# A change to a kernel

A Trainium2 kernel in Tile. Each change is traced through the code before it is run; then its result is given, and at the end why.

## The inputs

From the reference program:

~~~python
D_MODEL = 1024
BATCH = 1
SEQ = 512
DEPTH = 1
CHUNK = 64
N_META = 16
HEAD_DIM = 64
D_RW = D_MODEL // 2
H_RW = D_RW // HEAD_DIM
D_FX = D_MODEL // 2
H_FX = D_FX // HEAD_DIM
LORA_W = 64
LORA_A = 64
LORA_G = 128
D_FF = 4 * D_MODEL
QBLK = 128
C_RW = 3 * D_RW + LORA_W + LORA_A + LORA_G
C_FX = 3 * D_FX + H_FX
C_GATE = 2 * D_MODEL
C_IN = C_RW + C_FX + C_GATE
NORM_EPS = 1e-6
GN_EPS = 64e-5
DECAY_OFFSET = 0.5
kernel_name = "rwkv7_fox_gated_hybrid_trunk"
_drawn_inputs = setup_inputs
def setup_inputs(seed: int = 0) -> dict:
    key = jax.random.key(seed)
    ks = jax.random.split(key, 26)
    nrm = lambda k, shape, s: jax.random.normal(k, shape, jnp.float32) * s
    L = DEPTH
    return {
        "x": nrm(ks[0], (BATCH, SEQ, D_MODEL), 1.0),
        "meta": nrm(ks[1], (N_META, D_MODEL), 1.0),
        "norm_mix": 1.0 + nrm(ks[2], (L, D_MODEL), 0.02),
        "w_in": nrm(ks[3], (L, D_MODEL, C_IN), D_MODEL ** -0.5),
        "b_gate": nrm(ks[4], (L, C_GATE), 0.1),
        "b_f": 1.0 + nrm(ks[5], (L, H_FX), 0.5),
        "tm_mu": jax.random.uniform(ks[6], (L, C_RW), jnp.float32),
        "w0": jax.random.uniform(ks[7], (L, D_RW), jnp.float32, -4.0, 1.0),
        "w_lora_up": nrm(ks[8], (L, LORA_W, D_RW), LORA_W ** -0.5),
        "a0": nrm(ks[9], (L, D_RW), 0.1),
        "a_lora_up": nrm(ks[10], (L, LORA_A, D_RW), LORA_A ** -0.5),
        "g_lora_up": nrm(ks[11], (L, LORA_G, D_RW), LORA_G ** -0.5),
        "k_k": 0.85 + nrm(ks[12], (L, D_RW), 0.05),
        "k_a": 1.0 + nrm(ks[13], (L, D_RW), 0.05),
        "r_k": nrm(ks[14], (L, H_RW, HEAD_DIM), 0.1),
        "lnx_g": 1.0 + nrm(ks[15], (L, D_RW), 0.02),
        "lnx_b": nrm(ks[16], (L, D_RW), 0.02),
        "q_gain": 1.0 + nrm(ks[17], (L, HEAD_DIM), 0.02),
        "k_gain": 1.0 + nrm(ks[18], (L, HEAD_DIM), 0.02),
        "w_out_rw": nrm(ks[19], (L, D_RW, D_MODEL), D_RW ** -0.5),
        "w_out_fx": nrm(ks[20], (L, D_FX, D_MODEL), D_FX ** -0.5),
        "w_o": nrm(ks[21], (L, D_MODEL, D_MODEL), D_MODEL ** -0.5),
        "norm_mlp": 1.0 + nrm(ks[22], (L, D_MODEL), 0.02),
        "w_up": nrm(ks[23], (L, D_MODEL, D_FF), D_MODEL ** -0.5),
        "w_down": nrm(ks[24], (L, D_FF, D_MODEL), D_FF ** -0.5),
    }
def setup_inputs(seed=0):
    import zlib
    import numpy as np
    out = dict(_drawn_inputs(seed))
    spreads = {}
    factors = {'norm_mix': 3.954,
     'b_gate': 3.612,
     'a0': 4.921,
     'k_k': 64.0,
     'k_a': 3.592,
     'lnx_g': 186.686,
     'lnx_b': 196.254,
     'q_gain': 38.164,
     'k_gain': 38.022,
     'norm_mlp': 12.945}
    for name, (base, spread) in spreads.items():
        noise = np.random.default_rng([zlib.crc32(name.encode()), seed]).standard_normal(out[name].shape)
        drawn = base * np.exp(spread * noise) if base else spread * noise
        out[name] = __import__('jax').numpy.asarray(drawn.astype(out[name].dtype))
    for name, factor in factors.items():
        out[name] = (out[name] * factor).astype(out[name].dtype)
    return out
~~~

## The kernel

This version passes the check below.

~~~python
import math
from contextlib import ExitStack
import concourse.bass as bass
import concourse.tile as tile
from concourse import mybir
from concourse._compat import with_exitstack
F32 = mybir.dt.float32
F32R = mybir.dt.float32r
BF16 = mybir.dt.bfloat16
I32 = mybir.dt.int32
AF = mybir.ActivationFunctionType
ALU = mybir.AluOpType
AX = mybir.AxisListType
PSUM = bass.MemoryType.PSUM
DRAM = bass.MemoryType.DRAM
T = 528
NM = 16
S = 512
TP = 576
PADT = TP - T
NCH = 9
NBG = 7
HOLD = [None]*16
GB = 2
HT = T // 2
KB = 8
CDEC = math.exp(-0.5)
C_MU = 0
C_W0 = 14
C_A0 = 18
C_KK = 22
C_KA = 26
C_RK = 30
C_LG = 34
C_LB = 38
C_QG = 42
C_KG = 43
C_BG = 44
C_BF = 60
C_GN = 61
N_PAR = 69
B_LORA = 0
B_GD = 1
B_FL = 2
B_PAIR = 3
B_GATE = 3 + 24
def bc(ap, dim, n):
    shape = list(ap.shape)
    shape.insert(dim, n)
    return ap.unsqueeze(dim).to_broadcast(shape)
@with_exitstack
def kernel_body(ctx, tc, ht, x, win, par, cst, gain, lora, wout, wo, wup, wdn, out, dbg=None):
    nc = tc.nc
    dbg = dbg or {}
    mm = nc.tensor.matmul
    act = nc.scalar.activation
    V, G, A = nc.vector, nc.gpsimd, nc.scalar
    def dump(name, ap):
        if name in dbg:
            nc.sync.dma_start(dbg[name], ap)
    cp = ctx.enter_context(tc.tile_pool(name="cp", bufs=1))
    wp = ctx.enter_context(tc.tile_pool(name="wp", bufs=2))
    dr = ctx.enter_context(tc.tile_pool(name="dr", bufs=1, space=DRAM))
    xs = []
    cs = cp.tile([128, 4, 128], F32, name="cs")
    pr = cp.tile([128, N_PAR], F32, name="pr")
    ident, ones_blk, tmask, cmask = (cs[:, i, :] for i in range(4))
    pr1 = cp.tile([128, 14], F32, name="pr1")
    prh = cp.tile([128, 4, 4], F32, name="prh")
    qg8 = cp.tile([128, 1], F32, name="qg8")
    eps = cp.tile([128, 1], F32, name="eps")
    smask = cp.tile([128, NCH, 64], BF16, name="smask")
    def rsqrt(x, pool, tag, shape, iters=3):
        y = pool.tile(shape, F32, name=tag + "y", tag=tag + "y")
        w = pool.tile(shape, F32, name=tag + "w", tag=tag + "w")
        V.tensor_scalar(y.bitcast(I32), x.bitcast(I32), -0.5, float(0x5F3759DF), ALU.mult, ALU.add)
        c = 1.0
        for _ in range(iters):
            V.tensor_tensor(w, x, y, ALU.mult)
            V.tensor_tensor(w, w, y, ALU.mult)
            V.scalar_tensor_tensor(y, w, 3.0 * c * c, y, ALU.subtract, ALU.mult)
            c = -2.0 * c ** 3
        V.tensor_scalar(y, y, 1.0 / c, None, ALU.mult)
        return y
    def load_h(src, low, tag, bufs, behind=None):
        raw = wp.tile([128, 512], F32, name=tag + "raw", bufs=bufs[0])
        nc.sync.dma_start(raw, src)
        hi = wp.tile([128, 512], F32R, name=tag + "hi", bufs=bufs[1])
        lo = wp.tile([128, 512], F32R, name=tag + "lo", bufs=bufs[2])
        c = A.copy(hi, raw)
        if behind is not None:
            after(c, behind)
        low.tensor_tensor(lo, raw, hi.bitcast(F32), ALU.subtract)
        return hi, lo
    def load_w(src, low=V):
        return [load_h(src[:, 512 * j:512 * j + 512], low, "w", (3, 3, 3)) for j in range(2)]
    def wk(w, k):
        return [x[:, 128 * (k % 4):128 * (k % 4) + 128] for x in w[k // 4]]
    def after(ins, prev):
        tc.add_manual_dep(ins.ins, prev.ins.name, mybir.DependencyInfo(mybir.DependencyClass.NoSync, mybir.DependencyReason.DATA),
                          reason="one accumulation at a time")
    def pinned(prev):
        p = nc.scalar.preload_act_table_set("natural_log_exp_and_others")
        after(p, prev)
        return p
    def split(hi, lo, x):
        A.copy(hi, x)
        V.tensor_tensor(lo, x, hi.bitcast(F32), ALU.subtract)
    def passes(w, x):
        return ((w[0], x[0]), (w[0], x[1]), (w[1], x[0]))
    yp = ctx.enter_context(tc.tile_pool(name="yp", bufs=1))
    y_rw = yp.tile([128, 4, S], F32, name="y_rw")
    y_fx = yp.tile([128, 4, S], F32, name="y_fx")
    gates_d = [dr.tile([128, S], F32, name=f"gd{i}") for i in range(16)]
    with ExitStack() as st:
        up = st.enter_context(tc.tile_pool(name="up", bufs=1))
        ps = st.enter_context(tc.tile_pool(name="ps", bufs=2, space=PSUM))
        def ppj(name="ppj"):
            return ps.tile([128, 512], F32, name=name, tag="pj", bufs=2)
        def pat(name="pat"):
            return ps.tile([128, 512], F32, name=name, tag="at", bufs=2)
        def psm(name="psm"):
            return ps.tile([128, 512], F32, name=name, tag="sm", bufs=3)
        def pbg(name="pbg"):
            return ps.tile([128, 512], F32, name=name, tag="bg", bufs=1)
        uhi = up.tile([128, KB, T], F32R, name="uhi")
        ulo = up.tile([128, KB, T], F32R, name="ulo")
        U = (uhi, ulo)
        V.memset(eps, 1e-6)
        nc.scalar.preload_act_table_set("natural_log_exp_and_others")
        with tc.tile_pool(name="xp", bufs=2) as xp:
            ones = xp.tile([128, 128], F32, name="ones", bufs=1)
            V.memset(ones, 1.0)
            xt = xp.tile([128, 2, KB, HT], F32, name="xt", bufs=1)
            for t in range(2):
                for c in range(4):
                    nc.sync.dma_start(xt[:, t, 2 * c:2 * c + 2, :].rearrange("p a b -> p (a b)"), ht[t, c])
                if t == 0:
                    nc.sync.dma_start(pr, par)
                    w_first = load_w(win[B_FL], G)
            nc.sync.dma_start(cs.rearrange("p a b -> p (a b)"), cst)
            rss = []
            for t in range(2):
                pq = psm("pss")[:, :HT]
                for c in range(4):
                    sq = xp.tile([128, 2, HT], F32, name="sq", bufs=3)
                    act(sq, xt[:, t, 2 * c:2 * c + 2, :], AF.Square)
                    if c == 0:
                        acc = xp.tile([128, HT], F32, name="acc")
                        V.tensor_tensor(acc, sq[:, 0, :], sq[:, 1, :], ALU.add)
                    else:
                        for k in range(2):
                            V.tensor_tensor(acc, acc, sq[:, k, :], ALU.add)
                mm(pq, ones, acc, start=True, stop=True)
                rs = xp.tile([128, HT], F32, name="rs")
                act(rs, pq, AF.Ln, bias=eps, scale=1.0 / 1024)
                act(rs, rs, AF.Exp, scale=-0.5)
                rss.append(rs)
            for t in range(2):
                tk = slice(HT * t, HT * t + HT)
                for c in range(4):
                    for k in range(2 * c, 2 * c + 2):
                        V.scalar_tensor_tensor(xt[:, t, k, :], xt[:, t, k, :], pr[:, C_GN + k:C_GN + k + 1], rss[t], ALU.mult, ALU.mult)
                    kk = slice(2 * c, 2 * c + 2)
                    A.copy(uhi[:, kk, tk], xt[:, t, kk, :])
                    (V, G)[c % 2].tensor_tensor(ulo[:, kk, tk], xt[:, t, kk, :], uhi[:, kk, tk].bitcast(F32), ALU.subtract)
        V.tensor_scalar(pr1, pr[:, C_MU:C_MU + 14], -1.0, 1.0, ALU.mult, ALU.add)
        V.tensor_scalar(prh[:, 0, :], pr[:, C_W0:C_W0 + 4], 0.5, None, ALU.mult)
        V.tensor_scalar(prh[:, 1, :], pr[:, C_A0:C_A0 + 4], 0.5, None, ALU.mult)
        V.tensor_scalar(prh[:, 2, :], pr[:, C_KA:C_KA + 4], 0.5, None, ALU.mult)
        V.tensor_scalar(prh[:, 3, :], pr[:, C_KA:C_KA + 4], -0.5, 1.0, ALU.mult, ALU.add)
        V.tensor_scalar(qg8, pr[:, C_QG:C_QG + 1], 0.125, None, ALU.mult)
        G.memset(smask, 1.0)
        G.memset(smask[:, :, 0:1], 0.0)
        def proj(blk, evac, parts=((0, HT), (HT, T)), w=None):
            w = w or load_w(win[blk], G)
            for a0, a1 in parts:
                po = ppj("pj")[:, :a1 - a0]
                n = 0
                for k in range(KB):
                    for a, b in passes(wk(w, k), U):
                        mm(po, a, b[:, k, a0:a1], start=n == 0, stop=n == 23)
                        n += 1
                evac(po, slice(a0, a1))
        SEQ = ((NM, T),)
        rp = st.enter_context(tc.tile_pool(name="rp", bufs=1))
        def tshift(blk, dst):
            tm = rp.tile([128, 1 + T], F32, name="tm")
            V.memset(tm[:, 0:1], 0.0)
            def evac(po, sl):
                act(tm[:, sl.start + 1:sl.stop + 1], po, AF.Copy, scale=pr[:, C_MU + blk:C_MU + blk + 1])
                V.scalar_tensor_tensor(dst[:, sl], po, pr1[:, blk:blk + 1], tm[:, sl], ALU.mult, ALU.add)
            return evac
        fF = rp.tile([8, T], F32, name="fF", tag="lc")
        fF_d = dr.tile([8, T], F32, name="fF_d")
        f0 = rp.tile([8, T], F32, name="f0", tag="tha")
        f1 = rp.tile([8, T], F32, name="f1", tag="sq")
        proj(B_FL, lambda po, sl: act(f0[:, sl], po[:8], AF.Identity, bias=pr[:8, C_BF:C_BF + 1]), w=w_first)
        V.scalar_tensor_tensor(f1, f0, -1.0, f0, ALU.mult, ALU.max)
        act(f1, f1, AF.Exp, scale=-1.0)
        act(f1, f1, AF.Ln, bias=1.0)
        V.scalar_tensor_tensor(f1, f0, 0.0, f1, ALU.min, ALU.subtract)
        V.memset(f0, 1.0)
        V.tensor_tensor_scan(fF, f0, f1, 0.0, ALU.mult, ALU.add)
        nc.sync.dma_start(fF_d, fF)
        dump("F", fF)
        lhi = cp.tile([128, 2, T], F32R, name="lhi")
        llo = cp.tile([128, 2, T], F32R, name="llo")
        for blk in (B_LORA, B_GD):
            lf = rp.tile([128, TP], F32, name="lf", tag="okk")
            proj(blk, tshift(12 + blk, lf))
            if blk == B_LORA:
                act(lf[:64, :T], lf[:64, :T], AF.Tanh)
            else:
                act(lf[:, :T], lf[:, :T], AF.Tanh, scale=0.5)
                V.tensor_scalar(lf[:, :T], lf[:, :T], 0.5, 0.5, ALU.mult, ALU.add)
            split(lhi[:, blk, :], llo[:, blk, :], lf[:, :T])
        fp = st.enter_context(tc.tile_pool(name="fp", bufs=1))
        Tt = rp.tile([128, 2, NCH, 64], F32, name="Tt")
        G.memset(Tt, 0.0)
        def fox_features(p):
            def normed(blk, parts, gcol, name, aug, off):
                f = fp.tile([128, T], F32, name="ff", tag="ff")
                sq = fp.tile([128, T], F32, name="fsq", tag="fsq")
                def evac(po, sl):
                    s_ = act(sq[:, sl], po, AF.Square)
                    V.tensor_copy(f[:, sl], po)
                    pq = pat("pssq")[:, :sl.stop - sl.start]
                    mm(pq, ones_blk, sq[:, sl], start=True, stop=True)
                    pin = pinned(s_)
                    after(act(sq[:, sl], pq, AF.Ln, bias=eps, scale=1.0 / 64), pin)
                proj(blk, evac, parts)
                c0 = parts[0][0]
                act(sq[:, c0:], sq[:, c0:], AF.Exp, scale=-0.5)
                tiles = []
                for e in range(2):
                    hs = slice(64 * e, 64 * e + 64)
                    t = fp.tile([66, T - c0], F32, name=f"{name}{e}")
                    V.scalar_tensor_tensor(t[:64, :], f[hs, c0:], gcol[hs], sq[hs, c0:], ALU.mult, ALU.mult)
                    G.memset(t[64:66, :], off)
                    nc.sync.dma_start(t[aug:aug + 1, :], fF_d[2 * p + e:2 * p + e + 1, c0:])
                    tiles.append(t)
                return tiles
            b0 = B_PAIR + 6 * p
            q = normed(b0, SEQ, qg8, "qa", 64, -1.0)
            k = normed(b0 + 1, ((0, HT), (HT, T)), pr[:, C_KG:C_KG + 1], "ka", 65, 1.0)
            vf = fp.tile([128, T], F32, name="vf", tag="ff")
            proj(b0 + 2, lambda po, sl: A.copy(vf[:, sl], po))
            vt = fp.tile([128, 4, 128], F32, name="vt")
            vm = fp.tile([16, 128], F32, name="vm")
            pv = pat("pv")
            for j in range(4):
                nc.tensor.transpose(pv[:, 128 * j:128 * j + 128], vf[:, NM + 128 * j:NM + 128 * j + 128], ident)
            A.copy(vt.rearrange("p a b -> p (a b)"), pv)
            pvm = pat("pvm")
            nc.tensor.transpose(pvm[:16, :128], vf[:, :NM], ident)
            A.copy(vm, pvm[:16, :128])
            return q, k, vt, vm
        def attention(p, q, k, vt, vm):
            for i in range(4):
                n = NM + 128 * (i + 1)
                for e in range(2):
                    parts = [(0, n)] if n <= 512 else [(0, n - 256), (n - 256, n)]
                    scs, nms = [], []
                    for a, b in parts:
                        sc = pat("psc")[:, :b - a]
                        mm(sc, q[e][:, 128 * i:128 * i + 128], k[e][:, a:b], start=True, stop=True)
                        if b == n:
                            V.tensor_tensor(sc[:, b - a - 128:], sc[:, b - a - 128:], cmask, ALU.add)
                        nm = fp.tile([128, 1], F32, name="nm", bufs=4)
                        V.tensor_reduce(nm, sc, AX.X, ALU.max, negate=True)
                        scs.append(sc)
                        nms.append(nm)
                    if len(parts) == 2:
                        V.tensor_tensor(nms[0], nms[0], nms[1], ALU.min)
                    pe = fp.tile([128, T], F32, name="pe", bufs=2)
                    rsum = fp.tile([128, 2], F32, name="rsum", bufs=3)
                    for x, (a, b) in enumerate(parts):
                        act(pe[:, a:b], scs[x], AF.Exp, bias=nms[0], accum_out=rsum[:, x:x + 1])
                    if len(parts) == 2:
                        V.tensor_tensor(rsum[:, 0:1], rsum[:, 0:1], rsum[:, 1:2], ALU.add)
                    V.reciprocal(rsum[:, 0:1], rsum[:, 0:1])
                    V.tensor_scalar(pe[:, :n], pe[:, :n], rsum[:, 0:1], None, ALU.mult)
                    pt = pat("ppt")
                    ptm = pt[:16, 384:] if i < 3 else pat("ppm")[:16, :128]
                    nc.tensor.transpose(ptm, pe[:, :NM], ident)
                    for j in range(i + 1):
                        nc.tensor.transpose(pt[:, 128 * j:128 * j + 128], pe[:, NM + 128 * j:NM + 128 * j + 128], ident)
                    pT = fp.tile([128, 5, 128], F32, name="pT")
                    V.tensor_copy(pT[:, :i + 1, :].rearrange("p a b -> p (a b)"), pt[:, :128 * (i + 1)])
                    A.copy(pT[:16, 4, :], ptm)
                    hs = slice(64 * e, 64 * e + 64)
                    py = pat("py")
                    mm(py[hs, :128], vm[:, hs], pT[:16, 4, :], start=True, stop=False)
                    for j in range(i + 1):
                        mm(py[hs, :128], vt[:, j, hs], pT[:, j, :], start=False, stop=j == i)
                    A.copy(y_fx[hs, p, 128 * i:128 * i + 128], py[hs, :128])
        def v9(t):
            return t.rearrange("p (a b) -> p a b", b=64)
        def rw_prepare(g, pend):
            st_ = [Pair(2 * g + j, pend) for j in range(2)]
            for q in st_:
                q.decay()
                q.proj_k()
                q.proj_r()
                q.keys()
                q.proj_v()
                q.rows()
                q.scores()
            return [(q.L, q.Bm, q.bkT, q.ov, q.bv, q.lw) for q in st_]
        def pad(t):
            G.memset(t[:, :PADT], 0.0)
            return t[:, PADT:]
        class Pair:
            def __init__(self, p, pend):
                self.p, self.pend, self.b0 = p, pend, B_PAIR + 6 * p + 3
            def col(self, base):
                return pr[:, base + self.p:base + self.p + 1]
            def decay(self):
                p = self.p
                lw = [wp.tile([128, 2, 128], F32R, name=f"lw{i}", bufs=2) for i in range(2)]
                lraw = wp.tile([128, 512], F32, name="wraw", bufs=3)[:, :256]
                nc.sync.dma_start(lraw, lora[p])
                split(lw[0].rearrange("p a c -> p (a c)"), lw[1].rearrange("p a c -> p (a c)"), lraw)
                self.lw = lw
                def lora_up(rows, dst, bias):
                    for a0, a1 in ((0, HT), (HT, T)):
                        po = ppj("pup")[:, :HT]
                        for n, (a, b) in enumerate(passes([x[rows, 0, :] for x in lw], [x[rows, 0, a0:a1] for x in (lhi, llo)])):
                            mm(po, a, b, start=n == 0, stop=n == 2)
                        act(dst[:, a0:a1], po, AF.Tanh, bias=bias, scale=0.5)
                self.sg = sg = rp.tile([128, TP], F32, name="sg")
                sgr = pad(sg)
                lora_up(slice(0, 64), sgr, prh[:, 0, p:p + 1])
                self.tha = rp.tile([128, TP], F32, name="tha")
                lora_up(slice(64, 128), pad(self.tha), prh[:, 1, p:p + 1])
                V.tensor_scalar(sgr, sgr, 0.5, 0.5, ALU.mult, ALU.add)
                self.lc = lc = rp.tile([128, TP], F32, name="lc")
                V.tensor_tensor_scan(lc, smask.rearrange("p a b -> p (a b)"), sg, 0.0, ALU.mult, ALU.add)
                self.P = P = rp.tile([128, NCH, 64], F32, name="P")
                act(P.rearrange("p a b -> p (a b)"), lc, AF.Exp, scale=-CDEC)
                act(lc, lc, AF.Exp, scale=CDEC)
                V.tensor_copy(self.pend[:, p % 2, :], P[:, :, 63])
            def proj_k(self):
                self.okk = rp.tile([128, TP], F32, name="okk")
                proj(self.b0, tshift(3 * self.p, pad(self.okk)))
            def proj_r(self):
                self.orr = rp.tile([128, TP], F32, name="orr")
                proj(self.b0 + 1, tshift(3 * self.p + 1, pad(self.orr)))
            def proj_v(self):
                self.ov = rp.tile([128, TP], F32, name="ov", bufs=2)
                proj(self.b0 + 2, tshift(3 * self.p + 2, pad(self.ov)))
            def keys(self):
                p = self.p
                okr, thr, kp, pinv = self.okk[:, PADT:], self.tha[:, PADT:], self.sg, v9(self.lc)
                self.sq = sq = rp.tile([128, TP], F32, name="sq")
                s_ = act(sq[:, :T], okr, AF.Square, scale=self.col(C_KK))
                for hc in (slice(0, HT), slice(HT, T)):
                    pq = ppj("pkk")[:, :HT]
                    mm(pq, ones_blk, sq[:, hc], start=True, stop=True)
                    V.tensor_scalar(sq[:, hc], pq, 1e-24, None, ALU.max)
                pin = pinned(s_)
                after(act(sq[:, :T], sq[:, :T], AF.Ln), pin)
                act(sq[:, :T], sq[:, :T], AF.Exp, scale=-0.5)
                V.tensor_scalar(kp[:, PADT:], thr, prh[:, 2, p:p + 1], prh[:, 3, p:p + 1], ALU.mult, ALU.add)
                V.tensor_tensor(kp[:, PADT:], kp[:, PADT:], okr, ALU.mult)
                V.scalar_tensor_tensor(okr, okr, self.col(C_KK), sq[:, :T], ALU.mult, ALU.mult)
                kkn, kp3, tha3 = v9(self.okk), v9(kp), v9(self.tha)
                self.BK = BK = rp.tile([128, NCH, 3, 64], F32, name="BK", tag="BK")
                V.scalar_tensor_tensor(BK[:, :, 2, :], kkn, 0.5, pinv, ALU.mult, ALU.mult)
                V.scalar_tensor_tensor(BK[:, :, 0, :], tha3, 1.0, BK[:, :, 2, :], ALU.add, ALU.mult)
                A.copy(BK[:, :, 2, :], BK[:, :, 0, :])
                G.tensor_tensor(BK[:, :, 1, :], kp3, pinv, ALU.mult)
            def rows(self):
                kkn, r3, P, kp, sq = v9(self.okk), v9(self.orr), self.P, self.sg, self.sq
                self.L = []
                for e in range(2):
                    hs = slice(64 * e, 64 * e + 64)
                    l1 = rp.tile([128, NCH, 128], F32, name=f"L{e}", bufs=2)
                    V.scalar_tensor_tensor(l1[hs, :, 1:64], kkn[hs, :, 1:64], -1.0, P[hs, :, 0:63], ALU.mult, ALU.mult)
                    V.tensor_scalar(l1[hs, :, 0:1], kkn[hs, :, 0:1], -1.0, None, ALU.mult)
                    V.tensor_tensor(l1[hs, :, 64:128], r3[hs], P[hs], ALU.mult)
                    self.L.append(l1)
                G.tensor_tensor(sq[:, :S], self.orr[:, 64:], kp[:, 64:], ALU.mult)
                rkb = rp.tile([128, 128], F32, name="rkb")
                V.tensor_scalar(rkb, ones_blk, self.col(C_RK), None, ALU.mult)
                bp = ppj("pbn")
                mm(bp, rkb, sq[:, :S], start=True, stop=True)
                self.bv = bv = rp.tile([128, S], F32, name="bv", bufs=2)
                V.tensor_tensor(bv, bp, self.ov[:, 64:], ALU.mult)
                act(bv, bv, AF.Identity, bias=self.col(C_LB))
            def scores(self):
                BK, L = self.BK, self.L
                self.Bm = Bm = rp.tile([128, NCH, 128], F32, name="Bm", bufs=2)
                for c0 in range(0, NCH, 3):
                    for e in range(2):
                        hs, os = slice(64 * e, 64 * e + 64), slice(64 - 64 * e, 128 - 64 * e)
                        sp = psm("psr").rearrange("p (a b) -> p a b", b=128)
                        for j in range(3):
                            mm(sp[:, j, :], BK[hs, c0 + j, e:e + 2, :].rearrange("p a b -> p (a b)"), L[e][hs, c0 + j, :], start=True, stop=True)
                        V.tensor_tensor(Bm[hs, c0:c0 + 3, :], sp[hs, :3, :], bc(tmask[hs], 1, 3), ALU.mult)
                        V.tensor_tensor(L[e][os, c0:c0 + 3, :], sp[os, :3, :], bc(tmask[os], 1, 3), ALU.mult)
                self.bkT = bkT = rp.tile([128, 2, NCH, 64], F32, name="bkT", bufs=2)
                for c0, c1 in ((0, 3), (3, 6), (6, 9)):
                    part = BK[:, c0:c1].rearrange("p a b c -> p a (b c)")
                    G.tensor_tensor(part, part, self.P[:, c0:c1, 63:64].to_broadcast([128, c1 - c0, 192]), ALU.mult)
                    for e in range(2):
                        hs = slice(64 * e, 64 * e + 64)
                        pb = v9(psm("pbt"))
                        for c in range(c0, c1):
                            nc.tensor.transpose(pb[:, c - c0, :], BK[hs, c, e:e + 2, :].rearrange("p a b -> p (a b)"), ident[hs, hs])
                        A.copy(bkT[:, e, c0:c1, :], pb[:, :c1 - c0, :])
        def rw_inverse(Bms):
            n2 = 2 * NCH
            Ain = rp.tile([128, 32, 32], F32, name="Ain", tag="Ain")
            G.memset(Ain, 0.0)
            for qd in range(4):
                rs_ = slice(32 * qd, 32 * qd + 32)
                o = 32 * (qd % 2)
                for pr_ in range(2):
                    m_ = A.copy(Ain[rs_, :, NCH * pr_:NCH * pr_ + NCH].rearrange("p t n -> p n t"), Bms[pr_][rs_, :, o:o + 32])
            marks[f"inv{len(marks)}"] = m_
            AX_ = rp.tile([128, 2, 32, 32], F32, name="AX", tag="BK")
            At, X = AX_[:, 0], AX_[:, 1]
            V.transpose(At, Ain)
            G.memset(X, 0.0)
            G.memset(X.rearrange("p a b -> p (a b)")[:, 0:1024:33], 1.0)
            tmp = rp.tile([128, 256], F32, name="tmp", tag="yT")
            for s in range(31):
                m, w = 31 - s, s + 1
                t3 = tmp[:, :m * w].rearrange("p (a b) -> p a b", b=w)
                V.tensor_tensor(t3, At[:, s + 1:, s:s + 1].to_broadcast([128, m, w]), bc(X[:, s, :w], 1, m), ALU.mult)
                V.tensor_tensor(X[:, s + 1:, :w], X[:, s + 1:, :w], t3, ALU.add)
            Tn = At
            V.transpose(Tn, X.rearrange("p t j -> p j t"))
            TT = rp.tile([128, 32, 32], F32, name="TT", tag="Ain")
            V.transpose(TT, X)
            Tt2 = Tt.rearrange("p a b c -> p (a b) c")
            for qd in range(4):
                rs_ = slice(32 * qd, 32 * qd + 32)
                o = 32 * (qd % 2)
                A.copy(Tt2[rs_, :, o:o + 32], TT[rs_, :, :n2].rearrange("p t n -> p n t"))
            W = rp.tile([128, n2, 32], F32, name="W", tag="orr")
            for pr_ in range(2):
                pw = psm("pw")[:, :NCH * 32].rearrange("p (a b) -> p a b", b=32)
                for c in range(NCH):
                    for e in range(2):
                        r0, r1 = slice(64 * e, 64 * e + 32), slice(64 * e + 32, 64 * e + 64)
                        mm(pw[r1, c, :], Bms[pr_][r0, c, 32:64], Tn[r0, :, NCH * pr_ + c], start=True, stop=True)
                for e in range(2):
                    r1 = slice(64 * e + 32, 64 * e + 64)
                    A.copy(W[r1, NCH * pr_:NCH * pr_ + NCH], pw[r1])
            for pr_ in range(2):
                pw2 = psm("pw2")[:, :NCH * 32].rearrange("p (a b) -> p a b", b=32)
                for c in range(NCH):
                    for e in range(2):
                        r0, r1 = slice(64 * e, 64 * e + 32), slice(64 * e + 32, 64 * e + 64)
                        mm(pw2[r0, c, :], W[r1, NCH * pr_ + c, :], TT[r1, :, NCH * pr_ + c], start=True, stop=True)
                for e in range(2):
                    r0 = slice(64 * e, 64 * e + 32)
                    A.copy(Tt[r0, pr_, :, 32:64], pw2[r0])
        def rw_chain(g, pend, prs):
            y = y_rw[:, 2 * g:2 * g + 2, :].rearrange("p a (b c) -> p a b c", c=64)
            def new_uv(c):
                uv = rp.tile([128, 2, 2, 2, 64], F32, name="uv", bufs=2)
                pv = psm("pvt").rearrange("p (a b) -> p a b", b=128)
                for pr_ in range(2):
                    nc.tensor.transpose(pv[:64, pr_, :], prs[pr_][3][:, 64 * c:64 * c + 64], ident)
                for e in range(2):
                    os = slice(64 - 64 * e, 128 - 64 * e)
                    A.copy(uv[os, :, e, :, :], bc(pv[:64, :2, 64 * e:64 * e + 64], 1, 2))
                return uv
            uv = new_uv(0)
            for e in range(2):
                V.memset(uv[64 * e:64 * e + 64, 1, e, :, :], 0.0)
            hss = [slice(0, 64), slice(64, 128)]
            for c in range(NCH):
                ch = psm("pch")[:, :384].rearrange("p (a b c) -> p a b c", b=2, c=64)
                for pr_ in range(2):
                    for e, hs in enumerate(hss):
                        mm(ch[hs, 0, pr_, :], prs[pr_][0][e][:, c, :64], uv[:, 1, e, pr_, :], start=True, stop=True)
                Rs = rp.tile([128, 2, 64], F32, name="Rs", bufs=2)
                V.tensor_copy(Rs, ch[:, 0])
                for pr_ in range(2):
                    for hs in hss:
                        mm(ch[hs, 1, pr_, :], Tt[hs, pr_, c, :], Rs[hs, pr_], start=True, stop=True)
                for e, hs in enumerate(hss):
                    V.tensor_copy(uv[hs, 0, e], ch[hs, 1])
                if c < NCH - 1:
                    nxt = new_uv(c + 1)
                    for pr_ in range(2):
                        for e, hs in enumerate(hss):
                            mm(ch[hs, 2, pr_, :], prs[pr_][2][:, e, c, :], uv[:, 0, e, pr_, :], start=True, stop=True)
                    SP = rp.tile([128, 2, 64], F32, name="SP", bufs=2)
                    for e, hs in enumerate(hss):
                        G.tensor_tensor(SP[hs], uv[hs, 1, e], pend[hs, :, c:c + 1].to_broadcast([64, 2, 64]), ALU.mult)
                    for e, hs in enumerate(hss):
                        V.tensor_tensor(nxt[hs, 1, e], ch[hs, 2], SP[hs], ALU.add)
                if c > 0:
                    py = v9(psm("pyy"))
                    last = [None, None]
                    for pr_ in range(2):
                        for e, hs in enumerate(hss):
                            m1 = mm(py[hs, pr_, :], prs[pr_][0][e][:, c, 64:128], uv[:, 1, e, pr_, :], start=True, stop=False)
                            if last[e] is not None:
                                after(m1, last[e])
                            last[e] = mm(py[hs, pr_, :], prs[pr_][1][hs, c, 64:128], uv[hs, 0, e, pr_, :], start=False, stop=True)
                    A.copy(y[:, :, c - 1, :], py[:, :2, :])
                if c in (4, 8):
                    group_norm(g, y[:, :, c - 4:c, :], c - 4, prs)
                if c < NCH - 1:
                    uv = nxt
        def group_norm(g, y, c0, prs):
            st1 = rp.tile([128, 2, 4], F32, name="st1")
            V.tensor_reduce(st1, y, AX.X, ALU.add)
            V.tensor_scalar(st1, st1, 1.0 / 64, None, ALU.mult)
            V.tensor_tensor(y, y, bc(st1, 3, 64), ALU.subtract)
            ysq = rp.tile([128, 2, 4, 64], F32, name="ysq", tag="tha")
            act(ysq, y, AF.Square)
            st2 = rp.tile([128, 2, 4], F32, name="st2")
            V.tensor_reduce(st2, ysq, AX.X, ALU.add)
            V.tensor_scalar(st2, st2, 1.0 / 64, 64e-5, ALU.mult, ALU.add)
            rs = rsqrt(st2, rp, "rsg", [128, 2, 4])
            V.tensor_tensor(y, y, bc(rs, 3, 64), ALU.mult)
            for pr_ in range(2):
                p = 2 * g + pr_
                yT = rp.tile([128, 4, 64], F32, name="yT", bufs=1)
                pt = ppj("pyt").rearrange("p (a b) -> p a b", b=128)
                for i in range(4):
                    nc.tensor.transpose(pt[:64, i, :], y[:, pr_, i, :], ident)
                for e in range(2):
                    A.copy(yT[64 * e:64 * e + 64], pt[:64, :, 64 * e:64 * e + 64])
                yf = yT.rearrange("p a b -> p (a b)")
                V.scalar_tensor_tensor(yf, yf, pr[:, C_LG + p:C_LG + p + 1], prs[pr_][4][:, 64 * c0:64 * c0 + 256], ALU.mult, ALU.add)
                po = ppj("pg")[:, :256]
                lw = prs[pr_][5]
                for n, (a, b) in enumerate(passes([x[:, 1, :] for x in lw], [x[:, 1, NM + 64 * c0:NM + 64 * c0 + 256] for x in (lhi, llo)])):
                    mm(po, a, b, start=n == 0, stop=n == 2)
                V.tensor_tensor(y_rw[:, p, 64 * c0:64 * c0 + 256], yf, po, ALU.mult)
        def gates():
            for i in range(16):
                po = pbg("pg") if i < NBG or i % 3 == 0 else ppj("pg")
                n = 0
                for kh in range(2):
                    w = load_h(win[B_GATE + i][:, 512 * kh:512 * kh + 512], G, "g", (2, 2, 2), marks.get(HOLD[i]))
                    for k in range(4):
                        for a, b in passes([x[:, 128 * k:128 * k + 128] for x in w], U):
                            mm(po, a, b[:, 4 * kh + k, NM:], start=n == 0, stop=n == 23)
                            n += 1
                gt = wp.tile([128, S], F32, name="gt", bufs=1)
                act(gt, po, AF.Identity, bias=pr[:, C_BG + i:C_BG + i + 1])
                nc.sync.dma_start(gates_d[i], gt)
        marks = {}
        for g in range(2):
            pend = rp.tile([128, 2, NCH], F32, name="pend")
            prs = rw_prepare(g, pend)
            rw_inverse([x[1] for x in prs])
            ff = fox_features(2 * g)
            rw_chain(g, pend, prs)
            attention(2 * g, *ff)
            ff = fox_features(2 * g + 1)
            attention(2 * g + 1, *ff)
        gates()
        dump("y_rw", y_rw.rearrange("p a b -> p (a b)"))
        dump("y_fx", y_fx.rearrange("p a b -> p (a b)"))
    hp = ctx.enter_context(tc.tile_pool(name="hp", bufs=1))
    hres = hp.tile([128, 4, 1024], F32, name="hres")
    yhi = hp.tile([128, KB, S], F32R, name="yhi", tag="zhi")
    ylo = hp.tile([128, KB, S], F32R, name="ylo", tag="zlo")
    ps = ctx.enter_context(tc.tile_pool(name="ps2", bufs=4, space=PSUM))
    def ppo():
        return ps.tile([128, 512], F32, name="po")
    def ppd():
        return ps.tile([128, 512], F32, name="pd")
    with ExitStack() as st:
        mp = st.enter_context(tc.tile_pool(name="mp", bufs=1))
        for j, src in enumerate((y_rw, y_fx)):
            for k in range(4):
                split(yhi[:, 4 * j + k, :], ylo[:, 4 * j + k, :], src[:, k, :])
        mhi = mp.tile([128, KB, S], F32R, name="mhi")
        mlo = mp.tile([128, KB, S], F32R, name="mlo")
        for m in range(KB):
            w = load_w(wout[m])
            pp = []
            for br in range(2):
                g = mp.tile([128, S], F32, name=f"gl{br}", bufs=2)
                nc.sync.dma_start(g, gates_d[8 * br + m])
                act(g, g, AF.Tanh, scale=0.5)
                po = ppo()
                n = 0
                for k in range(4 * br, 4 * br + 4):
                    for a, b in passes(wk(w, k), (yhi, ylo)):
                        mm(po, a, b[:, k, :], start=n == 0, stop=n == 11)
                        n += 1
                V.scalar_tensor_tensor(g, g, 1.0, po, ALU.add, ALU.mult)
                pp.append(g)
            G.tensor_tensor(pp[0], pp[0], pp[1], ALU.add)
            merged = act(mhi[:, m, :], pp[0], AF.Copy, scale=0.5)
            V.scalar_tensor_tensor(mlo[:, m, :], pp[0], 0.5, mhi[:, m, :].bitcast(F32), ALU.mult, ALU.subtract)
        M = (mhi, mlo)
        wohi = mp.tile([128, KB, 512], F32R, name="wohi")
        wolo = mp.tile([128, KB, 512], F32R, name="wolo")
        gB = mp.tile([128, 1024], F32, name="gB2")
        nc.sync.dma_start(gB, gain.to_broadcast([128, 1024]))
        for i in range(4):
            nc.sync.dma_start(hres[:, i, :], x[128 * i:128 * i + 128, :])
        zhi = hp.tile([128, KB, S], F32R, name="zhi", tag="zhi")
        zlo = hp.tile([128, KB, S], F32R, name="zlo", tag="zlo")
        pin = pinned(merged)
        early = []
        for j in range(2):
            we = yp.tile([128, 2, 2, 512], F32R, name=f"we{j}", tag=("y_rw", "y_fx")[j])
            for x in range(2):
                raw = wp.tile([128, 512], F32, name="wraw", bufs=3)
                nc.sync.dma_start(raw, wup[j][:, 512 * x:512 * x + 512])
                split(we[:, x, 0, :], we[:, x, 1, :], raw)
            early.append([(we[:, x, 0, :], we[:, x, 1, :]) for x in range(2)])
        pd = [ppo() for i in range(4)]
        for b2 in range(4):
            w = load_w(wo[0, b2])
            for i, b1 in [(i, b1) for b1 in range(2) for i in range(4)] if b2 < 3 else [(i, b1) for i in range(4) for b1 in range(2)]:
                k = 2 * b2 + b1
                for n, (a, b) in enumerate(passes(M, w[b1])):
                    mm(pd[i], a[:, k, 128 * i:128 * i + 128], b, start=k == 0 and n == 0, stop=k == 7 and n == 2)
        for k in range(KB):
            raw = wp.tile([128, 512], F32, name="wraw", bufs=3)
            nc.sync.dma_start(raw, wo[1, k // 2][:, 512 * (k % 2):512 * (k % 2) + 512])
            split(wohi[:, k, :], wolo[:, k, :], raw)
        ssb = mp.tile([128, 4], F32, name="ssb")
        for i in range(4):
            hr = hres[:, i, :512]
            V.tensor_tensor(hr, hr, pd[i], ALU.add)
            xt = mp.tile([128, 1024], F32, name="xt2", bufs=2)
            act(xt[:, :512], hr, AF.Square, accum_out=ssb[:, i:i + 1])
            V.tensor_scalar(ssb[:, i:i + 1], ssb[:, i:i + 1], 1.0 / 1024, 1e-6, ALU.mult, ALU.add)
        for i in range(4):
            po = ppo()
            n = 0
            for k in range(KB):
                for a, b in passes(M, (wohi, wolo)):
                    mm(po, a[:, k, 128 * i:128 * i + 128], b[:, k, :], start=n == 0, stop=n == 23)
                    n += 1
            hr = hres[:, i, :]
            V.tensor_tensor(hr[:, 512:], hr[:, 512:], po, ALU.add)
            xt = mp.tile([128, 1024], F32, name="xt2", bufs=2)
            ss = mp.tile([128, 1], F32, name="ss2", bufs=2)
            act(xt[:, 512:], hr[:, 512:], AF.Square, accum_out=ss)
            a_ = act(ss, ss, AF.Ln, bias=ssb[:, i:i + 1], scale=1.0 / 1024)
            after(a_, pin)
            act(ss, ss, AF.Exp, scale=-0.5)
            tk = slice(128 * i, 128 * i + 128)
            for j in range(2):
                cols, kk = slice(512 * j, 512 * j + 512), slice(4 * j, 4 * j + 4)
                V.scalar_tensor_tensor(xt[:, cols], hr[:, cols], ss, gB[:, cols], ALU.mult, ALU.mult)
                pt = ppd().rearrange("p (b c) -> p b c", c=128)
                for k in range(4):
                    nc.tensor.transpose(pt[:, k, :], xt[:, 512 * j + 128 * k:512 * j + 128 * k + 128], ident)
                A.copy(zhi[:, kk, tk], pt)
                V.tensor_tensor(zlo[:, kk, tk], pt, zhi[:, kk, tk].bitcast(F32), ALU.subtract)
        dump("hres", hres.rearrange("p a b -> p (a b)"))
    Z = (zhi, zlo)
    with ExitStack() as st:
        dp = st.enter_context(tc.tile_pool(name="dp", bufs=1))
        for hh in range(2):
            fhi = dp.tile([128, 16, S], F32R, name="fhi")
            flo = dp.tile([128, 16, S], F32R, name="flo")
            F = (fhi, flo)
            def up_part(w, po, t0, t1):
                n = 0
                for k in range(KB):
                    for a, b in passes(wk(w, k), Z):
                        mm(po[:, t0:t1], a, b[:, k, t0:t1], start=n == 0, stop=n == 23)
                        n += 1
            def up_evac(b_, po):
                r = dp.tile([128, 512], F32, name="r", bufs=2)
                act(r, po, AF.Relu)
                s2 = dp.tile([128, 512], F32, name="s2", bufs=2)
                V.scalar_tensor_tensor(s2, po, 0.0, r, ALU.max, ALU.mult)
                A.copy(fhi[:, b_, :], s2)
                V.tensor_tensor(flo[:, b_, :], s2, fhi[:, b_, :].bitcast(F32), ALU.subtract)
            first = 0
            if hh == 0:
                ws, pos = early + [load_w(wup[2])], [ppo() for i in range(3)]
                for w, po in zip(ws, pos):
                    up_part(w, po, 0, 256)
                for b_ in range(3):
                    up_part(ws[b_], pos[b_], 256, 512)
                    up_evac(b_, pos[b_])
                first = 3
            for b_ in range(first, 16):
                w = load_w(wup[16 * hh + b_])
                po = ppo()
                up_part(w, po, 0, 512)
                up_evac(b_, po)
            for ch in range(2):
                pd = [ppd() for i in range(4)]
                for b2 in range(8):
                    w = load_w(wdn[hh, ch, b2])
                    for i, b1 in [(i, b1) for b1 in range(2) for i in range(4)] if b2 < 7 else [(i, b1) for i in range(4) for b1 in range(2)]:
                        b_ = 2 * b2 + b1
                        for n, (a, b) in enumerate(passes(F, w[b1])):
                            mm(pd[i], a[:, b_, 128 * i:128 * i + 128], b, start=b_ == 0 and n == 0, stop=b_ == 15 and n == 2)
                for i in range(4):
                    hr = hres[:, i, 512 * ch:512 * ch + 512]
                    V.tensor_tensor(hr, hr, pd[i], ALU.add)
                    if hh == 1:
                        nc.sync.dma_start(out[128 * i:128 * i + 128, 512 * ch:512 * ch + 512], hr)
def host_layout(x, meta, norm_mix, w_in, b_gate, b_f, tm_mu, w0, w_lora_up, a0, a_lora_up, g_lora_up, k_k, k_a, r_k,
                lnx_g, lnx_b, q_gain, k_gain, w_out_rw, w_out_fx, w_o, norm_mlp, w_up, w_down):
    import numpy as np
    def blocks(w):
        n = w.shape[1] // 128
        return w.reshape(8, 128, n, 128).transpose(2, 1, 0, 3).reshape(n, 128, 1024)
    w = w_in[0]
    rw, fx, gt = w[:, :1792], w[:, 1792:1792 + 1544], w[:, 1792 + 1544:]
    fl = np.zeros((1024, 128), w.dtype)
    fl[:, :8] = fx[:, 1536:]
    cols = [rw[:, 1536:], fl]
    for p in range(4):
        s = slice(128 * p, 128 * p + 128)
        cols += [fx[:, 512 * j:512 * j + 512][:, s] for j in (0, 1, 2)]
        cols += [rw[:, 512 * j:512 * j + 512][:, s] for j in (1, 0, 2)]
    win = blocks(np.concatenate(cols + [gt], axis=1))
    mu = tm_mu[0]
    par = []
    for p in range(4):
        for j in (1, 0, 2):
            par.append(mu[512 * j + 128 * p:512 * j + 128 * p + 128])
    par += [mu[1536:1664], mu[1664:1792]]
    for v in (w0[0], a0[0], k_k[0], k_a[0], r_k[0].reshape(-1), lnx_g[0], lnx_b[0]):
        par += list(v.reshape(4, 128))
    par += [np.concatenate([q_gain[0]] * 2), np.concatenate([k_gain[0]] * 2)]
    par += list(b_gate[0].reshape(16, 128))
    bf = np.zeros(128, b_f.dtype)
    bf[:8] = b_f[0]
    par.append(bf)
    par += list(norm_mix[0].reshape(8, 128))
    i = np.arange(128)
    tm = np.concatenate([(i[:, None] % 64) < i[None, :64], (i[:, None] % 64) <= i[None, :64]], axis=1)
    cst = np.concatenate([np.eye(128), i[:, None] // 64 == i[None, :] // 64, tm,
                          np.where(i[None, :] > i[:, None], -1e30, 0.0)], axis=1).astype(np.float32)
    wo_ = np.concatenate([w_out_rw[0], w_out_fx[0]], axis=0)
    wd = w_down[0].reshape(2, 8, 2, 128, 2, 512).transpose(0, 4, 1, 3, 2, 5).reshape(2, 2, 8, 128, 1024)
    return {
        "ht": np.concatenate([meta, x[0]], axis=0).T.reshape(4, 2, 128, 2, HT).transpose(3, 0, 2, 1, 4).reshape(2, 4, 128, 2 * HT),
        "x": x[0],
        "win": win,
        "par": np.stack(par, axis=1),
        "cst": cst,
        "gain": norm_mlp,
        "lora": np.stack([np.concatenate([w_lora_up[0], a_lora_up[0]], axis=0), g_lora_up[0]], axis=1)
        .reshape(128, 2, 4, 128).transpose(2, 0, 1, 3).reshape(4, 128, 256),
        "wout": blocks(wo_),
        "wo": w_o[0].reshape(4, 2, 128, 2, 512).transpose(3, 0, 2, 1, 4).reshape(2, 4, 128, 1024),
        "wup": blocks(w_up[0]),
        "wdn": wd,
    }
def kernel(**inputs):
    import numpy as np
    import concourse.bacc as bacc
    from concourse.bass_utils import run_bass_kernel_spmd
    packed = host_layout(**{k: np.asarray(v) for k, v in inputs.items()})
    nc = bacc.Bacc("TRN2", target_bir_lowering=False, num_devices=1)
    arrays, args = {}, []
    for name, a in packed.items():
        a = np.ascontiguousarray(a)
        arrays[f"in_{name}"] = a
        args.append(nc.dram_tensor(f"in_{name}", a.shape, mybir.dt.from_np(a.dtype), kind="ExternalInput").ap())
    out = nc.dram_tensor("out_0", (S, 1024), F32, kind="ExternalOutput").ap()
    with tile.TileContext(nc) as tc:
        kernel_body(tc, *args, out)
    r = run_bass_kernel_spmd(nc, [arrays], core_ids=[0])
    return r.results[0]["out_0"].reshape(1, S, 1024)
~~~

## The check

Each version is built for the chip and then run in the instruction-level simulator with its race detector on. The run must end, and the outputs must be finite and agree with the reference within bounds. A version can fail by a data race, a semaphore race, a deadlock, NaN or inf, wrong values, a read of memory that it has not written, or a refusal by the build. The simulator fills memory that was never written with NaN and refuses most reads of bytes that still belong to an earlier tile. Tile gives a tile its slot at its first write; tiles of one tag take their slots in the order in which the code first writes them, while other ready work may be reordered; a deadlock over slots is found when the kernel is built.

## Change 1, to the kernel above

~~~diff
--- before.py
+++ after.py
@@ -19,9 +19,14 @@
 TP = 576
 PADT = TP - T
 NCH = 9
-NBG = 7
+NBG = 11
 HOLD = [None]*16
 GB = 2
+ATB = 2
+PTB = 1
+SMB = 2
+PIPE = 1
+MRG = 1
 HT = T // 2
 KB = 8
 CDEC = math.exp(-0.5)
@@ -118,9 +123,11 @@
         def ppj(name="ppj"):
             return ps.tile([128, 512], F32, name=name, tag="pj", bufs=2)
         def pat(name="pat"):
-            return ps.tile([128, 512], F32, name=name, tag="at", bufs=2)
+            return ps.tile([128, 512], F32, name=name, tag="at", bufs=ATB)
+        def ppt(name="ppt"):
+            return ps.tile([128, 512], F32, name=name, tag="pt", bufs=PTB) if PTB else pat(name)
         def psm(name="psm"):
-            return ps.tile([128, 512], F32, name=name, tag="sm", bufs=3)
+            return ps.tile([128, 512], F32, name=name, tag="sm", bufs=SMB)
         def pbg(name="pbg"):
             return ps.tile([128, 512], F32, name=name, tag="bg", bufs=1)
         uhi = up.tile([128, KB, T], F32R, name="uhi")
@@ -257,44 +264,54 @@
             A.copy(vm, pvm[:16, :128])
             return q, k, vt, vm
         def attention(p, q, k, vt, vm):
-            for i in range(4):
+            def scored(i, e):
                 n = NM + 128 * (i + 1)
-                for e in range(2):
-                    parts = [(0, n)] if n <= 512 else [(0, n - 256), (n - 256, n)]
-                    scs, nms = [], []
-                    for a, b in parts:
-                        sc = pat("psc")[:, :b - a]
-                        mm(sc, q[e][:, 128 * i:128 * i + 128], k[e][:, a:b], start=True, stop=True)
-                        if b == n:
-                            V.tensor_tensor(sc[:, b - a - 128:], sc[:, b - a - 128:], cmask, ALU.add)
-                        nm = fp.tile([128, 1], F32, name="nm", bufs=4)
-                        V.tensor_reduce(nm, sc, AX.X, ALU.max, negate=True)
-                        scs.append(sc)
-                        nms.append(nm)
-                    if len(parts) == 2:
-                        V.tensor_tensor(nms[0], nms[0], nms[1], ALU.min)
-                    pe = fp.tile([128, T], F32, name="pe", bufs=2)
-                    rsum = fp.tile([128, 2], F32, name="rsum", bufs=3)
-                    for x, (a, b) in enumerate(parts):
-                        act(pe[:, a:b], scs[x], AF.Exp, bias=nms[0], accum_out=rsum[:, x:x + 1])
-                    if len(parts) == 2:
-                        V.tensor_tensor(rsum[:, 0:1], rsum[:, 0:1], rsum[:, 1:2], ALU.add)
-                    V.reciprocal(rsum[:, 0:1], rsum[:, 0:1])
-                    V.tensor_scalar(pe[:, :n], pe[:, :n], rsum[:, 0:1], None, ALU.mult)
-                    pt = pat("ppt")
-                    ptm = pt[:16, 384:] if i < 3 else pat("ppm")[:16, :128]
-                    nc.tensor.transpose(ptm, pe[:, :NM], ident)
-                    for j in range(i + 1):
-                        nc.tensor.transpose(pt[:, 128 * j:128 * j + 128], pe[:, NM + 128 * j:NM + 128 * j + 128], ident)
-                    pT = fp.tile([128, 5, 128], F32, name="pT")
-                    V.tensor_copy(pT[:, :i + 1, :].rearrange("p a b -> p (a b)"), pt[:, :128 * (i + 1)])
-                    A.copy(pT[:16, 4, :], ptm)
-                    hs = slice(64 * e, 64 * e + 64)
-                    py = pat("py")
-                    mm(py[hs, :128], vm[:, hs], pT[:16, 4, :], start=True, stop=False)
-                    for j in range(i + 1):
-                        mm(py[hs, :128], vt[:, j, hs], pT[:, j, :], start=False, stop=j == i)
-                    A.copy(y_fx[hs, p, 128 * i:128 * i + 128], py[hs, :128])
+                parts = [(0, n)] if n <= 512 else [(0, n - 256), (n - 256, n)]
+                scs, nms = [], []
+                for a, b in parts:
+                    sc = pat("psc")[:, :b - a]
+                    mm(sc, q[e][:, 128 * i:128 * i + 128], k[e][:, a:b], start=True, stop=True)
+                    if b == n:
+                        V.tensor_tensor(sc[:, b - a - 128:], sc[:, b - a - 128:], cmask, ALU.add)
+                    nm = fp.tile([128, 1], F32, name="nm", bufs=4)
+                    V.tensor_reduce(nm, sc, AX.X, ALU.max, negate=True)
+                    scs.append(sc)
+                    nms.append(nm)
+                if len(parts) == 2:
+                    V.tensor_tensor(nms[0], nms[0], nms[1], ALU.min)
+                pe = fp.tile([128, T], F32, name="pe", bufs=2)
+                rsum = fp.tile([128, 2], F32, name="rsum", bufs=3)
+                for x, (a, b) in enumerate(parts):
+                    act(pe[:, a:b], scs[x], AF.Exp, bias=nms[0], accum_out=rsum[:, x:x + 1])
+                if len(parts) == 2:
+                    V.tensor_tensor(rsum[:, 0:1], rsum[:, 0:1], rsum[:, 1:2], ALU.add)
+                V.reciprocal(rsum[:, 0:1], rsum[:, 0:1])
+                V.tensor_scalar(pe[:, :n], pe[:, :n], rsum[:, 0:1], None, ALU.mult)
+                return pe
+            def mixed(i, e, pe):
+                pt = ppt("ppt")
+                pm = ppt("ppm") if i == 3 or not MRG else pt
+                ptm = pt[:16, 384:] if i < 3 else pm[:16, :128]
+                nc.tensor.transpose(ptm, pe[:, :NM], ident)
+                for j in range(i + 1):
+                    nc.tensor.transpose(pt[:, 128 * j:128 * j + 128], pe[:, NM + 128 * j:NM + 128 * j + 128], ident)
+                pT = fp.tile([128, 5, 128], F32, name="pT")
+                V.tensor_copy(pT[:, :i + 1, :].rearrange("p a b -> p (a b)"), pt[:, :128 * (i + 1)])
+                A.copy(pT[:16, 4, :], ptm)
+                hs = slice(64 * e, 64 * e + 64)
+                py = (pm[:, 128:256] if i == 3 else pm[:, 384:512]) if MRG else ppt("py")[:, :128]
+                mm(py[hs], vm[:, hs], pT[:16, 4, :], start=True, stop=False)
+                for j in range(i + 1):
+                    mm(py[hs], vt[:, j, hs], pT[:, j, :], start=False, stop=j == i)
+                A.copy(y_fx[hs, p, 128 * i:128 * i + 128], py[hs])
+            todo = [(i, e) for i in range(4) for e in range(2)]
+            ready = []
+            for i, e in todo:
+                ready.append((i, e, scored(i, e)))
+                if len(ready) > PIPE:
+                    mixed(*ready.pop(0))
+            for x in ready:
+                mixed(*x)
         def v9(t):
             return t.rearrange("p (a b) -> p a b", b=64)
         def rw_prepare(g, pend):
~~~

### Trace

1. The diff, hunk by hunk.
 - Constants: `NBG` goes 7 to 11; `ATB = 2`, `PTB = 1`, `SMB = 2`, `PIPE = 1`, `MRG = 1` are new.
 - PSUM pools: tag `at` keeps 2 slots, a new tag `pt` gets 1 slot through `ppt`, and tag `sm` drops from 3 to 2.
 - `attention`: the body splits into `scored(i, e)` (tags `at`, `nm`, `pe`, `rsum`) and `mixed(i, e, pe)` (tags `pt`, `pT`, output `y_fx`). A driver keeps one scored item in hand. In `mixed`, `py` is now a slice of `pm`, and `pm` is `pt` itself unless `i == 3`.

2. PSUM space. Each `[128, 512]` F32 tile is 2048 bytes per partition, one bank. The tags sum to pj 2 + at 2 + pt 1 + sm 2 + bg 1 = 8 banks. The page on PSUM gives 8 banks per partition in the Trainium skill, so the pool fits exactly. The later pool `ps2` opens after this stack closes.

3. `NBG = 11`. In `gates()`, `pbg` serves i = 0..10, then 12 and 15; `ppj` serves 11, 13, 14. One gate's `po` gets 24 matmuls, is read by the one `act(gt, po, ...)`, and is then released. No second `bg` tile is needed for that read, so the single slot turns over.

4. `SMB = 2`, in `rw_chain`. Does any point need three live `sm` tiles?
 - First writes run: pv(0), ch(0), pv(1), ch(1), pv(2), pyy(1), ch(2), and so on.
 - c = 0: pv(0) is copied into `uv` and goes. ch(0) is live, pv(1) takes the other slot, and it is released by the two `A.copy(uv[os...])`. ch(0) ends with `V.tensor_tensor(nxt[hs, 1, e], ch[hs, 2], SP[hs], ALU.add)`, which needs no further PSUM tile.
 - c = 4: ch(4) is live and pv(5) takes the second slot. pv(5)'s copies need a slot of `uv` (bufs=2), the one of uv(3). Its last readers are the pyy(3) matmuls, written before ch(4), so they hang on nothing later. pyy(4) then takes the slot of pv(5) or ch(4).
 - c = 8: ch(8) and pyy(8) only.
 Two slots carry the chain.

5. `SMB = 2` elsewhere. `scores` has one `psr` read by two multiplies, then one `pbt` read by one copy. `pw` and `pw2` are each read by their copies before anything depends on a later tile. The two `pss` tiles at the start are each read by an `act`. Nothing holds one while asking for two more.

6. `scored`. For i = 0..2, n is 144, 272, 400: one `at` tile. For i = 3, n = 528 > 512, so the parts are (0, 272) and (272, 528). Both `sc` tiles stay live until their exponentials, because the bias `nms[0]` needs both reductions. That is two tiles in two slots, and each `act(pe[:, a:b], scs[x], ...)` needs no third. The mask slice starts at column 256 - 128 = 128 of part 1, in bounds.

7. The driver with `PIPE = 1`. Trip 1: `scored(0,0)`, list length 1. Trip 2: `scored(0,1)`, length 2, then `mixed(0,0)`. Last trip: `scored(3,1)`, then `mixed(3,0)`, then the tail runs `mixed(3,1)`. Does `pe` (bufs=2) suffice? When `scored(0,1)` writes, pe(0,0) is live: two slots. `scored(1,0)` needs pe(0,0)'s slot, and `mixed(0,0)`, written before it, is pe(0,0)'s last reader. `nm` and `rsum` end inside `scored`.

8. `mixed` with i < 3. `pm` is `pt`, one tile. The mixing order is:
 - `ptm = pt[:16, 384:]` is written by a transpose; the j transposes fill columns up to 128*(i+1) <= 384, disjoint from it.
 - `V.tensor_copy(pT[...], pt[...])` and `A.copy(pT[:16, 4, :], ptm)` read.
 - `py = pm[:, 384:512]` overwrites the area of `ptm`. The first matmul reads `pT[:16, 4, :]`, which follows the read of `ptm`, and the overlap in the bank is tracked besides.
 Could `start=True` on `py` damage the transposed data? The Trainium skill's PSUM page says that flag clears written-bits over the bank and quadrants, not data, and no accumulation is open in the rest of the bank. The second matmul has `start=False` over the same columns, whose bits the first set again. Values hold for i = 0, 1, 2.

9. `mixed` with i == 3. The lines are `pt = ppt("ppt")` and `pm = ppt("ppm") if i == 3 or not MRG else pt`. Here `pt` and `pm` are two tiles of tag `pt`, which has `bufs=PTB` = 1. A slot goes to a tile at its first write, and the order of first writes is the code's:
 - `nc.tensor.transpose(ptm, pe[:, :NM], ident)`, with `ptm = pm[:16, :128]`. This is the first write to `pm`, which takes the only slot.
 - `nc.tensor.transpose(pt[:, 0:128], ...)` at j = 0. This is the first write to `pt`, which needs the slot, so `pm` must be released.

10. When is `pm` released? After all its accessors. Those are the transpose, `A.copy(pT[:16, 4, :], ptm)`, the five matmuls into `py = pm[:, 128:256]`, and `A.copy(y_fx[hs, p, 384:512], py[hs])`. The matmuls for j = 0..3 read `pT[:, j, :]`. That is written by `V.tensor_copy(pT[:, :4, :]..., pt[:, :512])`, which reads `pt`. So: `pt`'s first write waits on `pm`'s release, that release waits on the `py` matmuls, those wait on the copy from `pt`, and the copy waits on `pt`'s transposes. The cycle closes on itself.

11. Does anything break the cycle? Another slot: `PTB = 1`, none. Another order of first writes: had `pt` come first, its release after the `V.tensor_copy` would free the slot, but the code writes `ptm` first and tiles of one tag keep that order. In the earlier code `py` was a separate tile, so `ppm` ended at `A.copy(pT[:16, 4, :], ptm)`, and `at` had two slots. With `MRG = 1`, `pm` outlives `pt`'s whole use.

12. Is the path reached? `attention(2 * g, *ff)` at g = 0 runs with i over 0..3, so `mixed(3, 0)` is traced in every build. No runtime value decides it.

13. Weighing. Space, `sm`, `bg`, `at`, `pe` and the i < 3 sharing all close. The i == 3 branch needs two simultaneous slots in a one-slot tag, on every schedule. Slot deadlocks are found when the kernel is built, so this should be met before any simulation. The forecast is a deadlock at `mixed(3, 0)` of the first attention.

Verdict before the run: it deadlocks (chance of passing: 3 in 100).

### Result

The version deadlocked.

~~~text
DeadlockException: Deadlock detected!
Tile ppt_2108 (needed by I-2111, InstMatmult from kernel.py::297) is waiting for a slot of tag 'pt' of pool 'ps' (bufs=1); all of that tag's slots are held by ppm_2109.
Tile qa0_3469 (needed by I-3471, InstMemset from kernel.py::247) is waiting for a slot of tag 'qa0' (without tag= or offset=, a tile's tag is its name) of pool 'fp' (bufs=1); all of that tag's slots are held by qa0_2186.
Tile qa1_3473 (needed by I-3475, InstMemset from kernel.py::247) is waiting for a slot of tag 'qa1' (without tag= or offset=, a tile's tag is its name) of pool 'fp' (bufs=1); all of that tag's slots are held by qa1_2190.
Tile ka0_3554 (needed by I-3556, InstMemset from kernel.py::247) is waiting for a slot of tag 'ka0' (without tag= or offset=, a tile's tag is its name) of pool 'fp' (bufs=1); all of that tag's slots are held by ka0_2271.
Tile ka1_3558 (needed by I-3560, InstMemset from kernel.py::247) is waiting for a slot of tag 'ka1' (without tag= or offset=, a tile's tag is its name) of pool 'fp' (bufs=1); all of that tag's slots are held by ka1_2275.
Tile psc_2355 (needed by I-2356, InstMatmult from kernel.py::273) is waiting for a slot of tag 'at' of pool 'ps' (bufs=2); all of that tag's slots are held by pv_2346, pvm_2352.
Tile vm_2345 (needed by I-2354, InstTensorCopy from kernel.py::264) is waiting for a slot of tag 'vm' (without tag= or offset=, a tile's tag is its name) of pool 'fp' (bufs=1); all of that tag's slots are held by vm_1511.
Tile vt_2344 (needed by I-2351, InstTensorCopy from kernel.py::261) is waiting for a slot of tag 'vt' (without tag= or offset=, a tile's tag is its name) of pool 'fp' (bufs=1); all of that tag's slots are held by vt_1510.
Tile fsq_3478 (needed by I-3516, InstActivation from kernel.py::233) is waiting for a slot of tag 'fsq' (without tag= or offset=, a tile's tag is its name) of pool 'fp' (bufs=1); all of that tag's slots are held by fsq_3424.
[cut]
~~~

## Trying a fix

Steps 9 to 11 found this fault: `ppt_2108`, needed by I-2111, waits for the one slot of tag `pt`, held by `ppm_2109`. A repair must end `pt` before `pm` begins; `PTB = 2` would need a ninth bank. The printed message is cut.

~~~diff
--- before.py
+++ after.py
@@ -293,9 +293,9 @@
                 pm = ppt("ppm") if i == 3 or not MRG else pt
                 ptm = pt[:16, 384:] if i < 3 else pm[:16, :128]
-                nc.tensor.transpose(ptm, pe[:, :NM], ident)
                 for j in range(i + 1):
                     nc.tensor.transpose(pt[:, 128 * j:128 * j + 128], pe[:, NM + 128 * j:NM + 128 * j + 128], ident)
                 pT = fp.tile([128, 5, 128], F32, name="pT")
                 V.tensor_copy(pT[:, :i + 1, :].rearrange("p a b -> p (a b)"), pt[:, :128 * (i + 1)])
+                nc.tensor.transpose(ptm, pe[:, :NM], ident)
                 A.copy(pT[:16, 4, :], ptm)
                 hs = slice(64 * e, 64 * e + 64)
~~~

At `i == 3`, `pt` is now filled and copied before the first write of `pm`, so its release waits on nothing in `pm`. For `i < 3` the moved transpose writes columns 384 to 511, outside those copied, and `py` still follows the read of `ptm`. PSUM stays at eight banks. A second deadlock that the first hid is the remaining risk; two live `sm` and two live `at` tiles at most make it small. Chance of passing: 90 in 100.

The patched version passed the check.

The run confirms that the two tiles of the `i == 3` branch can share the slot in turn; the patched version was not run on a chip. The patch cures the fault and keeps all of the change. It also changes the order where there was no fault: for `i < 3`, too, the transpose into `ptm` now follows the copy from `pt`. "A repair must end `pt` before `pm` begins" is too strong: `pm` could come from the two-slot tag `at`.

## Why change 1 failed

The rule comes from the stated slot order: a tile takes its slot at its first write and keeps it until its last accessor, so no access to a tile of a one-slot tag may wait for a tile of that tag that is first written later.

On a chip. The build stops while the instructions are being ordered, so no program exists and nothing reaches a chip.

The trace in hindsight. The forecast was right, and steps 9 and 10 decided it. Step 11 also held the way out: it says that the slot would come free after the `V.tensor_copy` if `pt` came first. The tile numbers support the first attention of step 13: `ppt_2108` lies between `vt_1510` and `vt_2344`; that it is `mixed(3, 0)` is likely.

Recounted: eight banks, thirteen `pbg` gates and three `ppj` gates, parts of 272 and 256 columns, five `py` matmuls at `i == 3`.

The patched version keeps `NBG = 11`, `SMB = 2`, `PIPE = 1` and the shared bank for `i < 3`. Its run agrees with steps 2 to 7, and with the values of step 8, though there the transpose into `ptm` now comes after the copy.

To carry over. When a change lengthens the life of a tile or moves tiles to a tag with fewer slots, list each tile's first write and last access. If the tile written first in a one-slot tag is released only after work that needs the second, the build deadlocks; cures are, for example, a second slot, taking one of the tiles from another tag with a free slot, or reordering the code so that no access to the tile written first waits for the other, as when the code finishes with one tile before it first writes the other.
